# A change to a kernel

A Trainium2 kernel in raw Bass. Each change is traced through the code before it is run; then its result is given, and at the end why.

## The inputs

From the reference program:

~~~python
D_MODEL = 2048
BATCH = 1
SEQ = 256
DEPTH = 2
HEAD_DIM = 128
N_MIX_HEADS = D_MODEL // HEAD_DIM
N_ATTN_HEADS = 3 * N_MIX_HEADS // 4
N_SGU_GROUPS = N_MIX_HEADS - N_ATTN_HEADS
SGU_GROUP = HEAD_DIM
ATTN_WIDTH = N_ATTN_HEADS * HEAD_DIM
SGU_WIDTH = N_SGU_GROUPS * SGU_GROUP
MIX_IN = 3 * ATTN_WIDTH + 2 * SGU_WIDTH
CHUNK = 128
DILATED_BRANCHES = ((128, 1), (512, 4), (2048, 16))
BRANCH_BLOCK = 128
ROPE_THETA = 500000.0
ROPE_DIM = HEAD_DIM // 4
CONV_WIDTH = 3
D_FF = -(-8 * D_MODEL // (3 * 256)) * 256
N_EVEN = (DEPTH + 1) // 2
N_ODD = DEPTH // 2
EPS = 1e-6
kernel_name = "hybrid_dilated_attn_sgu_shortconv_adaln"
_drawn_inputs = setup_inputs
def setup_inputs(seed: int = 0) -> dict:
    key = jax.random.key(seed)
    ks = jax.random.split(key, 20)
    nrm = jax.random.normal
    f32 = jnp.float32
    d = D_MODEL
    x = nrm(ks[0], (BATCH, SEQ, d), f32)
    c = nrm(ks[1], (BATCH, d), f32)
    positions = (jnp.arange(SEQ, dtype=jnp.int32)[None, :]
                 + jax.random.randint(ks[2], (BATCH, 1), 0, 4096, dtype=jnp.int32))
    ada_w = nrm(ks[3], (DEPTH, d, 6 * d), f32) * (0.5 * d ** -0.5)
    ada_b = nrm(ks[4], (DEPTH, 6 * d), f32) * 0.02
    norm_mix = 1.0 + 0.02 * nrm(ks[5], (DEPTH, d), f32)
    norm_ffn = 1.0 + 0.02 * nrm(ks[6], (DEPTH, d), f32)
    ab_w_in = nrm(ks[7], (N_EVEN, d, MIX_IN), f32) * d ** -0.5
    sgu_w = nrm(ks[8], (N_EVEN, N_SGU_GROUPS, CHUNK, CHUNK), f32) * CHUNK ** -0.5
    sgu_b = 1.0 + 0.1 * nrm(ks[9], (N_EVEN, N_SGU_GROUPS, CHUNK), f32)
    ab_w_out = nrm(ks[10], (N_EVEN, ATTN_WIDTH + SGU_WIDTH, d), f32) * (ATTN_WIDTH + SGU_WIDTH) ** -0.5
    conv_w_in = nrm(ks[11], (N_ODD, d, 3 * d), f32) * d ** -0.5
    conv_w = nrm(ks[12], (N_ODD, CONV_WIDTH, d), f32) * CONV_WIDTH ** -0.5
    conv_w_out = nrm(ks[13], (N_ODD, d, d), f32) * d ** -0.5
    ffn_w_gate = nrm(ks[14], (DEPTH, d, D_FF), f32) * d ** -0.5
    ffn_w_up = nrm(ks[15], (DEPTH, d, D_FF), f32) * d ** -0.5
    ffn_w_down = nrm(ks[16], (DEPTH, D_FF, d), f32) * D_FF ** -0.5
    final_norm = 1.0 + 0.02 * nrm(ks[17], (d,), f32)
    return {"x": x, "c": c, "positions": positions, "ada_w": ada_w, "ada_b": ada_b,
            "norm_mix": norm_mix, "norm_ffn": norm_ffn, "ab_w_in": ab_w_in,
            "sgu_w": sgu_w, "sgu_b": sgu_b, "ab_w_out": ab_w_out,
            "conv_w_in": conv_w_in, "conv_w": conv_w, "conv_w_out": conv_w_out,
            "ffn_w_gate": ffn_w_gate, "ffn_w_up": ffn_w_up, "ffn_w_down": ffn_w_down,
            "final_norm": final_norm}
def setup_inputs(seed=0):
    import zlib
    import numpy as np
    out = dict(_drawn_inputs(seed))
    spreads = {}
    factors = {'norm_mix': 4.439, 'norm_ffn': 6.395, 'sgu_b': 4.6, 'final_norm': 2.832}
    for name, (base, spread) in spreads.items():
        noise = np.random.default_rng([zlib.crc32(name.encode()), seed]).standard_normal(out[name].shape)
        drawn = base * np.exp(spread * noise) if base else spread * noise
        out[name] = __import__('jax').numpy.asarray(drawn.astype(out[name].dtype))
    for name, factor in factors.items():
        out[name] = (out[name] * factor).astype(out[name].dtype)
    return out
~~~

## The kernel

This version passes the check below. Parts that the changes do not touch are left out, as marked.

~~~python
from contextlib import ExitStack
import numpy as np
import concourse.bass as bass
from concourse import mybir
F32 = mybir.dt.float32
F32R = mybir.dt.float32r
I32 = mybir.dt.int32
ALU = mybir.AluOpType
ACT = mybir.ActivationFunctionType
AX_X = mybir.AxisListType.X
P = 128
D = 2048
S = 256
KT = D // P
# ... lines 15 to 17 left out
COLS = 512
# ... lines 19 to 32 left out
HIGH = 6
ADA_SLOTS = 6
ADA_COLS = 1024
SH_M, SC_M, G_M, SH_F, SC_F, G_F = range(6)
U_IN, U_OUT, U_F0, U_CI, U_CO, U_F1, U_END = 0, 44, 60, 192, 240, 256, 388
PIECES = 2 * U_END
Q, K, V, SG_U, SG_V = (0, 1, 2), (3, 4, 5), (6, 7, 8), 9, 10
# ... lines 40 to 50 left out
KEPT = {c: n for n, c in enumerate((0, 3, 1, 4, 2, 5, 9, 10))}
# ... lines 52 to 69 left out
GROUP_END[G_CI], GROUP_END[G_F1] = U_CI + 6, U_F1 + 6
# ... lines 71 to 90 left out
ADA = ([(0, SH_M, q) for q in range(4)] + [(0, G_M, n) for n in range(2)]
       + [(0, SH_F, q) for q in range(4)] + [(0, G_F, n) for n in range(2)]
       + [(1, w, n) for w in (SC_M, SH_M, SC_F, G_M, SH_F, G_F) for n in range(2)])
QUARTERS = 4
QUARTER_OF = {j: (k, q) for k, w in ((0, SH_M), (1, SH_F)) for q in range(4) for j in (ADA.index((0, w, q)),)}
GATES = ((0, G_M), (0, G_F), (1, G_M), (1, G_F))
OPS = [(j, k) for j in range(len(ADA)) for k in range(KT)]
ANGLES_AT, TRIG_AT = 3, 5
REDUCE_AT = {9: 1, 17: 2, 25: 3}
def is_row(j):
    return ADA[j][1] in (G_M, G_F)
def halves(j):
    return 1 if j in QUARTER_OF else 2
def cols_done(layer, which, n):
    j = ADA.index((layer, which, n))
    return COLS_BEFORE[j, halves(j) - 1] + 1
def rows_done(layer, which, n):
    return ROWS_BEFORE[ADA.index((layer, which, n)), 1] + 1
def norm_mod(k, layer, which, q):
# ... lines 110 to 116 stand in the diff
            return a0 + (a1 - a0) * (max(u, u0) - u0) // (u1 - u0)
SCORE_UNIT = (32, 33, 34, 35, 36, 37, 39, 40, 41, 42, 43, 44)
U_SG = 45
SCORE_AT = {u: n for n, u in enumerate(SCORE_UNIT)}
QK_TURNS = ((30, 0, 0, 0), (31, 0, 1, 0), (32, 0, 0, 1), (33, 0, 1, 1), (34, 1, 0, 0), (35, 1, 1, 0),
            (36, 1, 0, 1), (37, 1, 1, 1), (38, 2, 0, 0), (39, 2, 1, 0), (40, 2, 0, 1), (41, 2, 1, 1))
QK_TURNS = tuple(sorted(QK_TURNS))
QK_AT = {u: [b for b, q in enumerate(QK_TURNS) if q[0] == u] for u in range(U_SG + 2)}
QK_INDEX = {q[1:]: b for b, q in enumerate(QK_TURNS)}
BOUNDARY = [u + d for u in (U_F0, U_CI, U_F1) for d in (-2, -1, 0, 1)]
ADA_REDUCE = {}
for j in range(QUARTERS, len(ADA)):
    u = next(u for u in range(U_END) if ada_to(u) > OPS.index((j, KT - 1))) + 2
    free = [v for v in range(u, U_END) if v - 4 not in SCORE_UNIT and v not in BOUNDARY and not (is_row(j) and v - 4 in BOUNDARY)]
    ADA_REDUCE[j] = tuple(free[:halves(j)])
F_TURNS = {max(ADA_REDUCE[j][0], U_F0 + q + 1): q for j, (k, q) in QUARTER_OF.items() if k and q}
ADA_AT = {u: [(j, n) for j, at in ADA_REDUCE.items() for n, v in enumerate(at) if v == u] for u in range(U_END)}
REDUCED = [(q, 0) for q in range(QUARTERS)] + [r for u in range(U_END) for r in ADA_AT[u]]
RED_INDEX = {r: n for n, r in enumerate(REDUCED)}
ROWS_BEFORE = {r: sum(is_row(j) for j, n in REDUCED[:i]) for i, r in enumerate(REDUCED)}
COLS_BEFORE = {r: i - ROWS_BEFORE[r] for i, r in enumerate(REDUCED)}
RES = ([(G_OUT + n, n, t, n == 3) for n in range(4) for t in range(2)]
       + [(gate_group(0, 5) + 2 + n, n, t, False) for n in range(4) for t in range(2)]
       + [(gate_group(0, 10) + 2 + n, n, t, n == 3) for n in range(4) for t in range(2)]
       + [(G_CO + n, n, t, n == 3) for n in range(4) for t in range(2)]
       + [(gate_group(1, 5) + 2 + n, n, t, False) for n in range(4) for t in range(2)]
       + [(gate_group(1, 10) + 2 + n, n, t, n == 3) for n in range(4) for t in range(2)])
RES_GATE = ((0, G_M), (0, G_F), (0, G_F), (1, G_M), (1, G_F), (1, G_F))
R_OUT, R_F0, R_CO, R_F1 = 0, 8, 24, 32
BY_VE = [sum(r[3] for r in RES[:i]) for i in range(len(RES) + 1)]
# ... lines 147 to 154 stand in the diff
    done = [is_row(j) for v in range(u + 1) for j, n in ADA_AT[v]]
    return sum(done), len(done) - sum(done)
def heads_by(u):
    return sum(v + 4 <= u for v in SCORE_UNIT)
def acc_bank(g, t):
    return 2 * (g % 2) + t
def mod_column(layer, which, n):
    return 6 * KT * layer + KT * which + n
def decoder_kernel(nc, x_in, c_col, pos, ada_w, ada_b, g_mix, g_ffn, w_in, sgu_w, sgu_b, w_out,
                   conv_in, conv_w, conv_out, ff_gate, ff_up, ff_down, g_fin, freq_in, ident_in,
                   mask_in, out):
    with ExitStack() as ctx:
        def sb(name, shape, dt=F32):
            return ctx.enter_context(nc.sbuf_tensor(name, shape, dt))
        def sems(names):
            return [ctx.enter_context(nc.semaphore(n)) for n in names.split()]
        ARENA = 68
        sb("arena", [P, ARENA * 256])
# ... lines 173 to 175 left out
        xns = [at("xn0", 52, [3, COLS])] + 4 * [at("xn", 0, [3, COLS])]
        hfs = [at("hf0", 58, [3, COLS])] + 4 * [at("hf", 6, [3, COLS])]
        kept = at("kept", 0, [len(KEPT), 2, COLS])
        mixed = at("mixed", 0, [KT, 2 * S], F32R)
# ... lines 180 to 200 left out
        h = sb("h", [P, KT, 2 * S], F32R)
        final = nc.alloc_sbuf_tensor_at("final", [P, 8, COLS], F32, offset=nc.sbuf_base - KT * 2 * S * 4)
# ... lines 203 to 213 left out
        mod = sb("mod", [P, 12 * KT])
        adab = sb("adab", [P, 12 * KT])
        gain = sb("gain", [P, 4, KT])
        gsc = sb("gsc", [P, KT])
        cact = sb("cact", [P, KT])
        cwt = sb("cwt", [P, 3, KT])
# ... lines 220 to 234 left out
        ps = ctx.enter_context(nc.psum_tensor("ps", [P, 8, COLS], F32))
        Q_BANK, S_BANK, P_BANK, O_BANK, ADA_BANK = 4, 5, 6, 7, 7
# ... lines 237 to 243 left out
        ada_step, ada_init, red_done, mod_done, row_done = sems("ada_step ada_init red_done mod_done row_done")
# ... lines 245 to 249 left out
        xn_ready, turned, hf_ready, hf_ve, h_hi, h_ready = sems("xn_ready turned hf_ready hf_ve h_hi h_ready")
        front_hi, front_ready = sems("front_hi front_ready")
        rope_step, rope_ready, qk_turned, qk_copied = sems("rope_step rope_ready qk_turned qk_copied")
        sc_done, sc_used, mx_done, nmx_ready, e_done, rden_done, p_ready = sems(
            "sc_done sc_used mx_done nmx_ready e_done rden_done p_ready")
        pt_done, pt_copied, o_done, o_hi, o_ready = sems("pt_done pt_copied o_done o_hi o_ready")
        seeded, cols_summed = sems("seeded cols_summed")
        gelu_ready, mix_done, gated_ready, sg_turned, sg_hi, sg_ready = sems(
            "gelu_ready mix_done gated_ready sg_turned sg_hi sg_ready")
        y_turned, tap0, tap1, conv_ready = sems("y_turned tap0 tap1 conv_ready")
        gb_turned, cv_ready, cv_hi, cv_done = sems("gb_turned cv_ready cv_hi cv_done")
        act_turned, act_hi, act_ready = sems("act_turned act_hi act_ready")
        gained, out_ready, out_act = sems("gained out_ready out_act")
        N_CONST = 10
        def consumed(engine, v):
            if v in CLOSING:
                engine.wait_ge(acc_done[1], CLOSING[v] + 1)
            else:
                engine.wait_ge(piece_used, USED_TO[v + 1])
        def summed(engine, a):
# ... lines 270 to 279 stand in the diff
            t, q = TURNS[k][i]
            return h[:, 4 * q + m0:4 * q + m1, S * low + P * t:S * low + P * t + P]
        def columns_of(v, j):
            layer, which, n = ADA[j]
            return v[:, :].rearrange("p (w f) -> p w f", f=KT)[:, which:which + 2, 4 * n:4 * n + 4]
        def half_columns(v, j, n):
            layer, which, q = ADA[j]
            col = mod_column(layer, which, 8 * q + 4 * n)
            return v[:, col:col + 4]
        def row_columns(j, n):
            first = ADA_COLS * ADA[j][2] + COLS * n
            return slice(first, first + COLS)
        def kept_of(c, t):
            return kept[:, KEPT[c], t, :] if c in KEPT else vtok[:, t, COLS * (c - 6):COLS * (c - 5)]
        def fkept_of(c, w):
            return fkept[:, 2 * (2 - c) + w] if c < 3 else fkept3[:, w]
        def whole(engine, c):
            for t in range(2):
                freed(engine, LAST[c], t)
        def freed(engine, g, t):
            engine.wait_ge(acc_free[acc_bank(g, t)], g // 2 + 1)
# ... lines 301 to 345 left out
        def _(sp):
# ... lines 347 to 368 left out
            for a in range(ADA_SLOTS, KT):
# ... lines 370 to 372 left out
            for u in range(U_END):
# ... lines 374 to 378 left out
                if u == U_F1 + 8:
# ... lines 380 to 389 left out
        def _(pool):
# ... lines 391 to 416 left out
            for u in range(U_F0):
# ... lines 418 to 428 left out
        def _(sa):
# ... lines 430 to 439 left out
            def row_high_part(u):
                for j, n in ADA_AT.get(u + 1, ()):
                    if is_row(j):
                        gate = GATES.index(ADA[j][:2])
# ... lines 444 to 446 left out
                        summed(sa, OPS.index((j, KT - 1)))
# ... lines 448 to 474 left out
                sa.wait_ge(ms_ready, 2 * k + t + 1)
                nc.scalar.activation(std[:, t:t + 1], ms[:, t:t + 1], ACT.Sqrt, bias=eps[:, 0:1], scale=1.0 / D)\
                    .then_inc(std_ready, 1)
            def norm_xn(k, i):
                t, q = TURNS[k][i]
                sa.wait_ge(rstd_ready, 2 * k + t + 1)
                if i >= 3:
                    sa.wait_ge(turned, 8 * k + i - 2)
                nc.scalar.activation(xns[k][:, i % 3, :], x[:, t, COLS * q:COLS * q + COLS], ACT.Identity,
                                     scale=rstd[:, t:t + 1]).then_inc(xn_ready, 1)
            def norm_scaled(k, i, layer, sh, blocks=range(4)):
                t, q = TURNS[k][i]
                sa.wait_ge(turned, 8 * k + i + 1)
                sa.wait_ge(gsc_ready, norm_gain(k, q))
                sa.wait_ge(mod_done, norm_mod(k, layer, sh, q))
                if 8 * k + i >= 3:
                    sa.wait_ge(h_ready, 8 * k + i - 2)
                for m in blocks:
                    f = 4 * q + m
                    col = mod_column(layer, sh, f)
                    nc.scalar.activation(hfs[k][:, i % 3, P * m:P * m + P], ps[:, TURN_BANKS[k][i % len(TURN_BANKS[k])], P * m:P * m + P], ACT.Identity,
                                         bias=mod[:, col:col + 1], scale=gsc[:, f:f + 1]).then_inc(hf_ready, 1)
            def norm_hi(k, i):
                scaled(sa, k, i)
                nc.scalar.activation(h_of(k, i, 0, 4, 0), hf_of(k, i, 0, 4), ACT.Copy).then_inc(h_hi, 1)
            def norm_front(k, i, layer, sh):
# ... lines 501 to 508 stand in the diff
                if m is not None:
                    sa.wait_ge(o_done, m + 1)
                    nc.scalar.activation(mixed[:, m, 0:S], ps[:, O_BANK, 0:S], ACT.Copy).then_inc(o_hi, 1)
            def norm_quarter(q):
                for i in (2 * q, 2 * q + 1):
                    if q:
                        norm_scaled(0, i, 0, SH_M)
                        norm_hi(0, i)
                    else:
                        norm_front(0, i, 0, SH_M)
                for i in (2 * q + 3, 2 * q + 4):
                    if i < 8:
                        norm_xn(0, i)
            def keep_visit(v, t):
                if v not in BEFORE or v in SEEDED:
                    evict(kept_of(VISITS[v][0], t), v, t)
                if v + 2 < G_OUT and v + 2 in SEEDED:
                    seed(kept_of(VISITS[v + 2][0], t), v + 2, t, BEFORE[v + 2])
            def norm(k, layer, sh, u):
                nc.scalar.activation(warm[:, k - 1:k], eps[:, 1:2], ACT.Sqrt)
                hi_next(u - 2, 0)
                hi_next(u - 2, 1)
                square(NORM_RES[k] + 6)
# ... lines 532 to 542 stand in the diff
                hi_next(u + 1, 0)
                hi_next(u + 1, 1)
                norm_later(k, layer, sh, 2)
            def norm_later(k, layer, sh, q):
                for i in (2 * q, 2 * q + 1):
                    if i + 2 < 8:
                        norm_xn(k, i + 2)
                    norm_scaled(k, i, layer, sh)
            def norm_first(u):
                nc.scalar.activation(warm[:, 0:1], eps[:, 1:2], ACT.Sqrt)
                hi_next(u - 2, 0)
                hi_next(u - 2, 1)
                square(NORM_RES[1] + 6)
# ... lines 556 to 566 stand in the diff
                for half in HALVES:
                    nd, nu = len(half), 8 * len(half)
                    silu_at, prod_at, turn_at = chunk_frames(f, half)
                    for n in range(nu + 4 * nd):
                        if u0 + (2 if f else 0) <= u + n < u0 + FEED_UNITS - 2:
                            hi_next(u + n, 0)
                            if n in silu_at:
                                c = silu_at[n]
                                for t in range(2):
                                    if c:
                                        freed(sa, gate_group(f, c - 1) + 1, t)
                                    evict(silu[:, t, :], gate_group(f, c), t, ACT.Silu)
                            if f == 0 and u == u0 and n < 8 * F_VISITED:
                                for t in range(2):
                                    if n < 6 * F_VISITED:
                                        k, c, w = F_UNITS[n]
                                        evict(fkept_of(c, w)[:, t, :], G_F0 + n, t)
                                    if 2 * F_VISITED <= n + 2 < 8 * F_VISITED:
# ... lines 585 to 587 left out
                            if f and u + n == u0 + 3:
                                norm_later(3, 1, SH_F, 3)
                            if u + n in F_TURNS:
                                q = F_TURNS[u + n]
                                for i in (2 * q, 2 * q + 1):
                                    norm_scaled(1, i, 0, SH_F)
                                for i in (2 * q + 3, 2 * q + 4):
                                    if i < 8:
                                        norm_xn(1, i)
# ... lines 597 to 625 left out
            for i in range(3):
                norm_xn(0, i)
# ... lines 628 to 632 left out
            for n in range(U_SG + 2):
                v = VISIT_AT.get(n)
                hi_next(n, 0)
                for t in range(2):
                    if v is not None:
# ... lines 638 to 651 left out
                if m is not None:
                    sa.wait_ge(rden_done, m + 1)
                    for q, (a, b) in enumerate(((0, P), (P, 3 * P))):
                        nc.scalar.activation(prob[:, m % 2, a:b], prob[:, m % 2, a:b], ACT.Identity,
# ... lines 656 to 664 left out
                if m is not None:
# ... lines 666 to 671 left out
                if m is not None:
# ... lines 673 to 693 left out
            norm_first(U_F0)
            feed(0, U_F0)
            norm(2, 1, SH_M, U_CI)
            for n in range(2, 51):
                u, g = U_CI + n, G_CI + n // 4
# ... lines 699 to 711 left out
                if n == 3:
                    norm_later(2, 1, SH_M, 3)
                if i < 4 and step in (9, 10):
# ... lines 715 to 718 left out
                    for m in range(2):
                        k = 2 * b + m
                        nc.scalar.activation(taps[:, k % 4, :], ps[:, 4 + b % 2, S * m:S * m + S], ACT.Identity,
# ... lines 722 to 736 left out
            norm(3, 1, SH_F, U_F1)
            feed(1, U_F1)
# ... lines 739 to 743 left out
            for n in range(2):
                sa.wait_ge(gained, 3 + n + 1)
                nc.scalar.activation(final[:, 4 + n, :], final[:, 4 + n, :], ACT.Identity, scale=rstd[:, 1:2]).then_inc(out_act, 1)
        @block.vector
        def _(ve):
# ... lines 749 to 757 left out
            def ada_op(a):
# ... lines 759 to 773 left out
                else:
                    if k:
                        ve.wait_ge(ada_step, KT * j + k)
                    nc.vector.scalar_tensor_tensor(out=to, in0=src, scalar=c, in1=to, op0=ALU.mult, op1=ALU.add)\
                        .then_inc(ada_step, 1)
            def ada_ops(u):
                for a in range(ada_to(u - 1), ada_to(u)):
                    ada_op(a)
# ... lines 782 to 824 left out
                ve.wait_ge(std_ready, 2 * k + t + 1)
                nc.vector.reciprocal(rstd[:, t:t + 1], std[:, t:t + 1]).then_inc(rstd_ready, 1)
            def low_part(k, i, m0, m1):
                nc.vector.tensor_tensor(h_of(k, i, m0, m1, 1), hf_of(k, i, m0, m1), h_of(k, i, m0, m1, 0).bitcast(F32),
                                        ALU.subtract).then_inc(front_ready if m1 == 2 else h_ready, 1)
            def norm_lo(k, i):
                if k:
                    scaled(ve, k, i)
                    nc.vector.tensor_copy(h_of(k, i, 0, 4, 0), hf_of(k, i, 0, 4)).then_inc(h_hi, 1)
                ve.wait_ge(h_hi, 8 * k + i + 1)
                low_part(k, i, 0, 4)
            def norm_scaled(k, i, layer, sh, blocks):
                t, q = TURNS[k][i]
                ve.wait_ge(turned, 8 * k + i + 1)
                ve.wait_ge(gsc_ready, norm_gain(k, q))
                ve.wait_ge(mod_done, norm_mod(k, layer, sh, q))
                for m in blocks:
                    f = 4 * q + m
                    col = mod_column(layer, sh, f)
                    nc.vector.tensor_scalar(hfs[k][:, i % 3, P * m:P * m + P],
                                            ps[:, TURN_BANKS[k][i % len(TURN_BANKS[k])], P * m:P * m + P],
                                            gsc[:, f:f + 1], mod[:, col:col + 1], ALU.mult, ALU.add).then_inc(hf_ve, 1)
            def norm_front(k, i, layer, sh):
                if k:
                    norm_scaled(k, i, layer, sh, range(2))
                    scaled(ve, k, i, 2)
# ... lines 851 to 860 stand in the diff
                scale_gain(layer, sh + 1, 0, of)
                scale_gain(layer, sh + 1, 1, of)
                lo_next(u - 2, 0)
                residual(NORM_RES[k] + 6)
                mean(k, 0)
                inverse(k, 0)
                lo_next(u - 2, 1)
                norm_front(k, 0, layer, sh)
                residual(NORM_RES[k] + 7)
                lo_next(u - 1, 0)
                mean(k, 1)
                inverse(k, 1)
                lo_next(u - 1, 1)
                norm_front(k, 1, layer, sh)
                lo_next(u, 0)
# ... lines 876 to 886 stand in the diff
            def residual(r):
                g, n, t, on_ve = RES[r]
                layer, which = RES_GATE[r // 8]
                ve.wait_ge(acc_done[t], g + 1)
                ve.wait_ge(row_done, rows_done(layer, which, n // 2))
                if r >= 2 and RES[r - 2][3]:
                    ve.wait_ge(x_ve, BY_VE[r - 1])
                elif r >= 2:
                    ve.wait_ge(x_pool, BY_POOL[r - 1])
                nc.vector.tensor_tensor(tmp[:, r % 2, :], ps[:, acc_bank(g, t), :], grow[:, COLS * n:COLS * n + COLS],
                                        ALU.mult).then_inc(acc_free[acc_bank(g, t)], 1)
                if on_ve:
                    freed(ve, g, t)
                    ve.wait_ge(x_pool, BY_POOL[r])
                    xs = x[:, t, COLS * n:COLS * n + COLS]
                    nc.vector.tensor_tensor(xs, xs, tmp[:, r % 2, :], ALU.add).then_inc(x_ve, 1)
            def norm_first(u):
                lo_next(u - 2, 0)
                residual(NORM_RES[1] + 6)
                mean(1, 0)
                inverse(1, 0)
                lo_next(u - 2, 1)
                norm_front(1, 0, 0, SH_F)
                residual(NORM_RES[1] + 7)
                lo_next(u - 1, 0)
                mean(1, 1)
# ... lines 913 to 920 stand in the diff
                    nd, nu = len(half), 8 * len(half)
                    silu_at, prod_at, turn_at = chunk_frames(f, half)
                    for n in range(nu + 4 * nd):
                        if u0 + (2 if f else 0) <= u + n < u0 + FEED_UNITS - 2:
                            lo_next(u + n, 0)
                            if n in prod_at:
                                c = prod_at[n]
                                g = gate_group(f, c) + 1
                                for t in range(2):
                                    e = 2 * (CHUNKS * f + c) + t
                                    freed(ve, g - 1, t)
                                    if e >= 2:
                                        ve.wait_ge(act_turned, e - 1)
                                    ve.wait_ge(acc_done[t], g + 1)
                                    nc.vector.tensor_tensor(prod[:, t, :], ps[:, acc_bank(g, t), :], silu[:, t, :],
                                                            ALU.mult).then_inc(acc_free[acc_bank(g, t)], 1)
                            if n >= nu and (n - nu) % nd == nd - 1:
                                r = (R_F0, R_F1)[f] + (8 if half[0] else 0) + 2 * ((n - nu) // nd)
# ... lines 939 to 946 stand in the diff
                                    k = 4 * (c - half[0])
                                    ve.wait_ge(act_hi, 2 * (CHUNKS * f + c) + t + 1)
                                    nc.vector.tensor_tensor(act[:, k:k + 4, S + P * t:S + P * t + P],
                                                            ps[:, 4 + t, :].rearrange("p (m t) -> p m t", m=4),
                                                            act[:, k:k + 4, P * t:P * t + P].bitcast(F32), ALU.subtract)\
                                        .then_inc(act_ready, 1)
                            keep_mod(u + n)
                            ada_ops(u + n)
                            if u + n in F_TURNS:
                                norm_lo(1, 2 * F_TURNS[u + n])
                                norm_lo(1, 2 * F_TURNS[u + n] + 1)
                    u += nu + 4 * nd
            def head_lo(n):
                m = SCORE_AT.get(n - 4)
                if m is not None:
                    ve.wait_ge(o_hi, m + 1)
                    nc.vector.tensor_tensor(mixed[:, m, S:2 * S], ps[:, O_BANK, 0:S], mixed[:, m, 0:S].bitcast(F32),
# ... lines 964 to 970 left out
            def angle(n, ins):
                ins.then_inc(ang_step, 1)
# ... lines 973 to 988 left out
            for a in range(KT):
# ... lines 990 to 1004 left out
            for n in range(U_SG + 2):
                m = SCORE_AT.get(n - 1)
                if m is not None:
# ... lines 1008 to 1010 left out
                if m is not None:
# ... lines 1012 to 1048 left out
                ada_ops(n)
# ... lines 1050 to 1052 left out
            for n in range(U_SG + 2 - U_OUT, 14):
# ... lines 1054 to 1057 left out
                        residual(R_OUT + 2 * m + 1)
                lo_next(U_OUT + n, 1)
                head_lo(U_OUT + n)
                keep_mod(U_OUT + n)
                ada_ops(U_OUT + n)
            norm_first(U_F0)
            feed(0, U_F0)
            norm(2, 1, SH_M, 1, U_CI)
            for n in range(2, 51):
                u, g = U_CI + n, G_CI + n // 4
                i, step = n // 12, n % 12
                lo_next(u, 0)
                if i < 4 and step == 7:
                    for t in range(2):
                        ve.wait_ge(acc_done[t], g + 1)
                        freed(ve, g - 1, t)
                        if i:
                            ve.wait_ge(y_turned, 2 * i)
# ... lines 1076 to 1083 stand in the diff
                        for m in range(2):
                            k = 2 * b + m
                            if d == 1:
                                ve.wait_ge(tap0, 2 * b + 2)
                            else:
                                ve.wait_ge(tap1, k + 1)
                            nc.vector.scalar_tensor_tensor(
                                out=taps[:, k % 4, d:S], in0=ps[:, 4 + b % 2, S * m:S * m + S - d],
                                scalar=cwt[:, 2 - d, k:k + 1], in1=taps[:, k % 4, d:S], op0=ALU.mult, op1=ALU.add)\
                                .then_inc((tap1, conv_ready)[d - 1], 1)
                if i and step == 1:
                    for p in range(2):
                        b = 2 * (i - 1) + p
                        ve.wait_ge(gb_turned, b + 1)
                        ve.wait_ge(conv_ready, 2 * b + 2)
                        nc.vector.tensor_tensor(convd[:, 2 * p:2 * p + 2, :],
                                                ps[:, 6 - 2 * p, :].rearrange("p (m t) -> p m t", m=2),
# ... lines 1101 to 1108 left out
                ada_ops(u)
            for n in range(3, 14):
# ... lines 1111 to 1116 left out
                ada_ops(U_CO + n)
            norm(3, 1, SH_F, 3, U_F1)
            feed(1, U_F1)
# ... lines 1120 to 1148 left out
        def _(pe):
            def half_unit(u, g, t, first, last, of, k0, half):
# ... lines 1151 to 1155 left out
                for k in range(2):
# ... lines 1157 to 1162 left out
                    ins = nc.tensor.matmul(to, low, whi[v % HIGH][:, k, :], start=False, stop=end, skip_group_check=on)
                if last and half == 1:
                    ins.then_inc(acc_done[t], 1)
                elif t == 1:
                    ins.then_inc(piece_used, 1)
            def begin(g, t):
                if g in SEEDED:
                    pe.wait_ge(seeded, 2 * SEEDED.index(g) + t + 1)
                elif g >= 2:
                    freed(pe, g - 2, t)
            def unit(u, g, n, nu, of, ready=None, value=None, k0=None):
                by_tokens = ((0, 0), (1, 0), (0, 1), (1, 1))
                by_pieces = ((0, 0), (0, 1), (1, 0), (1, 1))
                for half, t in by_tokens if n == nu - 1 else by_pieces:
                        if n == 0 and half == 0:
                            begin(g, t)
                        if ready is front_ready:
                            pe.wait_ge((h_ready if half else front_ready), value(t))
                        elif ready is not None and half == 0:
                            pe.wait_ge(ready, value(t))
                        half_unit(u, g, t, n == 0 and g not in SEEDED, n == nu - 1, of, 4 * n if k0 is None else k0, half)
            def tokens_unit(u, g, t, n, nu, of, k0=None, between=None, front=None):
                if n == 0:
                    begin(g, t)
                for half in range(2):
                    if front is not None:
                        pe.wait_ge((front_ready, h_ready)[half], (2 * front + t, 8 * front + t)[half] + 1)
                    half_unit(u, g, t, n == 0, n == nu - 1, of, 4 * n if k0 is None else k0, half)
                    if half == 0 and between is not None:
# ... lines 1192 to 1196 left out
            def ready_sums(j, n):
                summed(pe, OPS.index((j, KT - 1)))
# ... lines 1199 to 1203 left out
            def reduce_cols(j):
                pe.wait_ge(ones_ready, 1)
                sums = ready_sums(j, 0)
                for n in range(8):
                    ins = nc.tensor.matmul(ps[:, ADA_BANK, COLS - 8 + n:COLS - 7 + n], sums[:, P * n:P * n + P],
                                           ones_r[:, 0:1].bitcast(F32), start=True, stop=True)
                ins.then_inc(red_done, 1)
            def turn_cols(j, n):
                sums = ready_sums(j, n)
                for m in range(4):
                    col = COLS * n + P * m
                    ins = turn(ps[:, ADA_BANK, P * m:P * m + P], sums[:, col:col + P])
                ins.then_inc(red_done, 1)
# ... lines 1217 to 1222 left out
                                 start=False, stop=True).then_inc(red_done, 1)
            def idle_work(n):
                pe.wait_ge(ones_ready, 1)
                for _ in range(n):
                    nc.tensor.matmul(ps[:, acc_bank(1, 1), :].rearrange("p (m q) -> p m q", m=4), ones_r[:, :],
                                     ones_r[:, :].unsqueeze(1).to_broadcast([P, 4, P]), start=True, stop=True)
            def reduce_ada(u):
                for j, n in ADA_AT[u]:
                    if heads_by(u):
                        pe.wait_ge(o_ready, min(HEADS, heads_by(u)))
                    if is_row(j):
                        reduce_row(j, n)
                    elif j in QUARTER_OF:
                        reduce_cols(j)
                    else:
                        turn_cols(j, n)
            def turn(to, src):
                return nc.tensor.transpose(to, src, ident[:, :])
            def norm_turn(k, i):
                pe.wait_ge(xn_ready, 8 * k + i + 1)
                banks = TURN_BANKS[k]
                if i >= len(banks):
                    scaled(pe, k, i - len(banks))
                for m in range(4):
                    ins = turn(ps[:, banks[i % len(banks)], P * m:P * m + P], xns[k][:, i % 3, P * m:P * m + P])
                ins.then_inc(turned, 1)
            def norm_units(k, u, g):
                tokens_unit(u, g, 0, 0, 4, h, front=k)
                tokens_unit(u + 1, g + 1, 0, 0, 4, h, None, (k, 1))
                tokens_unit(u, g, 1, 0, 4, h, None, (k, 2), k)
                tokens_unit(u + 1, g + 1, 1, 0, 4, h, None, (k, 3))
                for n in range(2, 8):
                    q = n // 2
                    if n in (2, 4):
                        norm_turn(k, n + 2)
                        norm_turn(k, n + 3)
                    unit(u + n, g + n % 2, q, 4, h, None if n % 2 else h_ready, lambda t: 8 * k + 2 * q + t + 1)
                    reduce_ada(u + n)
            def feed(f, u0):
                u = u0
                for half in HALVES:
                    nd, nu = len(half), 8 * len(half)
                    silu_at, prod_at, turn_at = chunk_frames(f, half)
                    for n in range(nu + 4 * nd):
                        if f == 0 and u == u0 and n < 8 * F_VISITED:
                            k, c, w = F_UNITS[n]
                            if n == 0:
                                tokens_unit(u0, G_F0, 0, 0, 1, h, front=1)
                                tokens_unit(u0 + 1, G_F0 + 1, 0, 0, 1, h, None, (1, 1))
                                tokens_unit(u0, G_F0, 1, 0, 1, h, front=1)
                                tokens_unit(u0 + 1, G_F0 + 1, 1, 0, 1, h)
                            elif n > 1:
                                unit(u0 + n, G_F0 + n, 0, 1, h, h_ready, lambda t: 8 + 2 * k + t + 1, 4 * k)
                        elif u + n >= u0 + 8:
# ... lines 1277 to 1289 left out
                        if f == 0 or u + n >= u0 + 8:
# ... lines 1291 to 1293 left out
                            if n in turn_at:
                                c = turn_at[n]
                                for t in range(2):
# ... lines 1297 to 1300 left out
                                    for m in range(4):
                                        ins = turn(ps[:, 4 + t, P * m:P * m + P], prod[:, t, P * m:P * m + P])
                                    ins.then_inc(act_turned, 1)
                            reduce_ada(u + n)
                    u += nu + 4 * nd
            def out_unit(n):
# ... lines 1307 to 1312 left out
                unit(U_OUT + n, G_OUT + m, ks.index(k), 4, mixed, ready, lambda t: value, 4 * k)
            def heads_out(n):
                m = SCORE_AT.get(n - 4)
                if m is not None:
# ... lines 1317 to 1330 left out
            for k in range(7, 11):
                summed(pe, OPS.index((0, k)))
                idle_work(3)
            norm_turn(0, 0)
            for k in range(12, 15):
                summed(pe, OPS.index((0, k)))
# ... lines 1337 to 1340 left out
            for n in range(U_SG + 2):
                if n < 44:
                    v, c, k = IN_UNITS[n]
                    ks = VISITS[v][1]
                    unit(n, v, ks.index(k), len(ks), h, (h_ready if k else front_ready) if n == FIRST_OF[k] else None,
# ... lines 1346 to 1352 left out
                for b in QK_AT[n]:
# ... lines 1354 to 1359 left out
                    for m in range(2):
                        for t in range(2):
                            col = P * (2 * p + m)
                            ins = turn(ps[:, Q_BANK, S * m + P * t:S * m + P * t + P], kept[:, KEPT[(Q, K)[kind][i]], t, col:col + P])
                    ins.then_inc(qk_turned, 1)
                m = SCORE_AT.get(n)
                if m is not None:
# ... lines 1367 to 1374 left out
                if m is not None:
# ... lines 1376 to 1378 left out
                    for q in range(3):
                        ins = turn(ps[:, P_BANK, P * q:P * q + P], prob[:, m % 2, P * q:P * q + P])
                    ins.then_inc(pt_done, 1)
                heads_out(n)
                if n == U_SG:
# ... lines 1384 to 1387 left out
                    for t in range(2):
                        for g in range(GROUPS):
                            cols = slice(P * g, P * g + P)
                            ins = nc.tensor.matmul(ps[:, S_BANK - t, cols], wst[:, g, :], kept[:, KEPT[SG_V], t, cols],
                                                   start=True, stop=True)
                        ins.then_inc(mix_done, 1)
                if n == U_SG + 1:
                    pe.wait_ge(gated_ready, 2 * GROUPS)
                    for p in range(2):
                        for m in range(2):
                            for t in range(2):
                                col = P * (2 * p + m)
                                ins = turn(ps[:, S_BANK - p, S * m + P * t:S * m + P * t + P], gated[:, t, col:col + P])
                        ins.then_inc(sg_turned, 1)
# ... lines 1402 to 1407 left out
            feed(0, U_F0)
            norm_units(2, U_CI, G_CI)
            for n in range(8, 50):
                u = U_CI + n
# ... lines 1412 to 1416 left out
                if i < 4 and step in (9, 10):
# ... lines 1418 to 1424 left out
                    for m in range(2):
                        for t in range(2):
                            col = P * (2 * p + m)
                            ins = turn(ps[:, 4 + p, S * m + P * t:S * m + P * t + P], yt[:, t, col:col + P])
                    ins.then_inc(y_turned, 1)
                if i and step == 1:
                    freed(pe, G_CI + 3 * i - 1, 0)
                    freed(pe, G_CI + 3 * i - 1, 1)
                    for p in range(2):
# ... lines 1434 to 1438 left out
                        for m in range(2):
                            for t in range(2):
                                col = P * (2 * p + m)
                                ins = turn(ps[:, 6 - 2 * p, S * m + P * t:S * m + P * t + P], gb[:, t, col:col + P])
                        ins.then_inc(gb_turned, 1)
# ... lines 1444 to 1451 left out
            norm_units(3, U_F1, G_F1)
            feed(1, U_F1)
# ... lines 1454 to 1498 left out
~~~

## The check

Each version is built for the chip and then run in the instruction-level simulator with its race detector on. The run must end, and the outputs must be finite and agree with the reference within bounds. A version can fail by a data race, a semaphore race, a deadlock, NaN or inf, wrong values, a read of memory that it has not written, or a refusal by the build. The simulator fills memory that was never written with NaN and refuses most reads of bytes that still belong to an earlier tile.

## Change 1, to the kernel above

~~~diff
--- before.py
+++ after.py
@@ -110,7 +110,7 @@
     return cols_done(layer, which, q // 2 if k > 1 else q)
 def norm_gain(k, q):
     return 8 + 2 * (k - 2) + q // 2 + 1 if k > 1 else 4 * k + q + 1
-ADA_PACE = ((-1, KT), (8, 32), (16, 48), (24, 64), (33, 80), (42, 93), (50, 108), (U_F0 - 1, 124), (U_F0 + 19, 160), (U_F0 + 42, 192), (U_F1 + 14, 384), (U_END, 384))
+ADA_PACE = ((-1, KT), (8, 32), (16, 48), (24, 64), (33, 80), (42, 93), (50, 108), (U_F0 - 1, 124), (U_F0 + 19, 160), (U_F0 + 42, 192), (U_CI - 3, 284), (U_CI + 3, 286), (U_F1 - 3, 362), (U_F1 + 3, 364), (U_F1 + 24, 384), (U_END, 384))
 def ada_to(u):
     for (u0, a0), (u1, a1) in zip(ADA_PACE, ADA_PACE[1:]):
         if u <= u1:
@@ -147,8 +147,11 @@
 BY_POOL = [i - BY_VE[i] for i in range(len(RES) + 1)]
 NORM_RES = (None, R_OUT, R_F0 + 8, R_CO, R_F1 + 8)
 NORM_OF = {r: k for k in range(1, 5) for r in range(NORM_RES[k], NORM_RES[k] + 8)}
-SCALED_VE = [(k, i) for k in (1, 2, 3) for i in (0, 1)]
-SCALED_SA = [(k, i) for k in range(4) for i in range(8) if (k, i) not in SCALED_VE]
+SHARED = [(k, i) for k in (1, 2, 3) for i in (0, 1)]
+BY_SA = {}
+for _k in range(4):
+    for _i in range(8):
+        BY_SA[_k, _i] = max(BY_SA.values(), default=0) + (2 if (_k, _i) in SHARED else 4)
 TURN_BANKS = ((4, 5, 6), (4, 5, 6), (4, 5, 6), (4, 5, 6))
 TURNS = 5 * [[(t, q) for q in range(4) for t in range(2)]]
 def reduced_by(u):
@@ -270,10 +273,12 @@
             j, k = OPS[a]
             engine.wait_ge(ada_step, KT * j + k + 1)
         def scaled(engine, k, i, blocks=4):
-            if (k, i) in SCALED_VE:
-                engine.wait_ge(hf_ve, 4 * SCALED_VE.index((k, i)) + blocks)
+            if (k, i) in SHARED:
+                engine.wait_ge(hf_ve, 2 * SHARED.index((k, i)) + 2)
+                if blocks == 4:
+                    engine.wait_ge(hf_ready, BY_SA[k, i])
             else:
-                engine.wait_ge(hf_ready, 4 * SCALED_SA.index((k, i)) + blocks)
+                engine.wait_ge(hf_ready, BY_SA[k, i] - 4 + blocks)
         def hf_of(k, i, m0, m1):
             return hfs[k][:, i % 3, P * m0:P * m1].rearrange("p (m t) -> p m t", m=m1 - m0)
         def h_of(k, i, m0, m1, low):
@@ -501,8 +506,13 @@
                 norm_scaled(k, i, layer, sh, range(2))
                 scaled(sa, k, i, 2)
                 nc.scalar.activation(h_of(k, i, 0, 2, 0), hf_of(k, i, 0, 2), ACT.Copy).then_inc(front_hi, 1)
+                norm_back(k, i, layer, sh)
+            def norm_back(k, i, layer, sh):
                 norm_scaled(k, i, layer, sh, range(2, 4))
-                scaled(sa, k, i)
+                if k:
+                    sa.wait_ge(hf_ready, BY_SA[k, i])
+                else:
+                    scaled(sa, k, i)
                 nc.scalar.activation(h_of(k, i, 2, 4, 0), hf_of(k, i, 2, 4), ACT.Copy).then_inc(h_hi, 1)
             def head_hi(n):
                 m = SCORE_AT.get(n - 4)
@@ -532,11 +542,14 @@
                 norm_std(k, 0)
                 norm_xn(k, 0)
                 hi_next(u - 1, 0)
+                norm_back(k, 0, layer, sh)
                 hi_next(u - 1, 1)
                 square(NORM_RES[k] + 7)
                 norm_std(k, 1)
-                for i in range(1, 4):
-                    norm_xn(k, i)
+                norm_xn(k, 1)
+                norm_xn(k, 2)
+                norm_back(k, 1, layer, sh)
+                norm_xn(k, 3)
                 hi_next(u, 0)
                 hi_next(u, 1)
                 norm_later(k, layer, sh, 1)
@@ -556,11 +569,14 @@
                 norm_std(1, 0)
                 norm_xn(1, 0)
                 hi_next(u - 1, 0)
+                norm_back(1, 0, 0, SH_F)
                 hi_next(u - 1, 1)
                 square(NORM_RES[1] + 7)
                 norm_std(1, 1)
                 norm_xn(1, 1)
-                for i in range(2, 5):
+                norm_xn(1, 2)
+                norm_back(1, 1, 0, SH_F)
+                for i in range(3, 5):
                     norm_xn(1, i)
             def feed(f, u0):
                 u = u0
@@ -851,10 +867,6 @@
                     nc.vector.tensor_copy(h_of(k, i, 0, 2, 0), hf_of(k, i, 0, 2)).then_inc(front_hi, 1)
                 ve.wait_ge(front_hi, 2 * k + i + 1)
                 low_part(k, i, 0, 2)
-                if k:
-                    norm_scaled(k, i, layer, sh, range(2, 4))
-                    scaled(ve, k, i)
-                    nc.vector.tensor_copy(h_of(k, i, 2, 4, 0), hf_of(k, i, 2, 4)).then_inc(h_hi, 1)
                 ve.wait_ge(h_hi, 8 * k + i + 1)
                 low_part(k, i, 2, 4)
             def norm(k, layer, sh, of, u):
@@ -876,11 +888,11 @@
                 lo_next(u, 1)
                 norm_lo(k, 2)
                 norm_lo(k, 3)
-                for d in (-2, -1, 0):
-                    ada_ops(u + d)
                 lo_next(u + 1, 0)
                 lo_next(u + 1, 1)
-                ada_ops(u + 1)
+                norm_later(k, 2)
+                for d in (-2, -1, 0, 1):
+                    ada_ops(u + d)
             def norm_later(k, q):
                 norm_lo(k, 2 * q)
                 norm_lo(k, 2 * q + 1)
@@ -913,8 +925,6 @@
                 inverse(1, 1)
                 lo_next(u - 1, 1)
                 norm_front(1, 1, 0, SH_F)
-                ada_ops(u - 2)
-                ada_ops(u - 1)
             def feed(f, u0):
                 u = u0
                 for half in HALVES:
@@ -939,8 +949,11 @@
                                 residual(r)
                                 residual(r + 1)
                             lo_next(u + n, 1)
-                            if f and u + n in (u0 + 2, u0 + 4):
-                                norm_later(3, (u + n - u0) // 2 + 1)
+                            if f and u + n == u0 + 4:
+                                norm_later(3, 3)
+                            if f == 0 and u + n == u0:
+                                ada_ops(u0 - 2)
+                                ada_ops(u0 - 1)
                             if n in turn_at:
                                 c = turn_at[n]
                                 for t in range(2):
@@ -1076,8 +1089,8 @@
                         nc.vector.tensor_tensor(yt[:, t, :], ps[:, acc_bank(g, t), :], gc[:, t, :], ALU.mult)\
                             .then_inc(acc_free[acc_bank(g, t)], 1)
                 lo_next(u, 1)
-                if n in (2, 4):
-                    norm_later(2, n // 2 + 1)
+                if n == 4:
+                    norm_later(2, 3)
                 if i < 4 and step in (9, 10):
                     b = 2 * i + step - 9
                     for d in (1, 2):
~~~

### Trace

1. The hunks, in order.
 - `ADA_PACE` gets new knots around `U_CI` and `U_F1`. This moves ada ops and `ADA_REDUCE`.
 - `SCALED_VE`/`SCALED_SA` become `SHARED` and the cumulative `BY_SA`. This touches targets of `hf_ready` and `hf_ve`.
 - `scaled` waits on both counters for a shared turn.
 - ScalarE `norm_back` is split off. It touches the `hf` slots, `h`, PSUM banks 4 and 5, `hf_ready` and `h_hi`.
 - ScalarE `norm` and `norm_first` call `norm_back(k, 0)` and `norm_back(k, 1)`, and reorder `norm_xn`.
 - VectorE `norm_front` loses blocks 2 and 3 and their `h_hi` increment.
 - VectorE `norm` and `norm_first` move `norm_later(k, 2)` and several `ada_ops`.
 - VectorE `feed` and the conv loop drop the old `norm_later` of q = 2 and place `ada_ops(u0 - 2)` and `ada_ops(u0 - 1)`.

2. Pace: are mods still ready in time? `U_CI` is 192 and `U_F1` is 256. The knots are (189, 284), (195, 286), (253, 362), (259, 364), (280, 384). Layer 1 SH_M is j = 14, 15 and ends at op 255. From (102, 192) to (189, 284) the slope is 92/87, so `ada_to` reaches 256 at u = 163 and the reduction follows at about 165, before 192. Layer 1 SH_F is j = 20, 21 and ends at op 351. `286 + 76*(u-195)//58` reaches 352 at u = 246, so it reduces at 248 and 249, before `BOUNDARY` 254. Layer 1 G_M ends at op 319, reached at u = 221, ahead of `U_CO` = 240. Layer 1 G_F ends at op 383, reached at 280, with reduction from 282. Its first residual follows the first half of the feed's gate and up units. The pace closes on these numbers.

3. Counts of `hf_ready`. `BY_SA` is 4, 8, ..., 32 for k = 0, then 34, 36, 40, ..., 60 for k = 1, then 62, 64, 68, ... for k = 2. ScalarE issues two activations for each shared turn (`range(2, 4)`) and four for the others, in increasing i. The last, (3, 7), is 116 = 128 - 12. `hf_ve` gains two per shared turn, matching `2 * SHARED.index((k, i)) + 2`. With `blocks == 2` VectorE waits only for its own two. For k = 0 the wait is `BY_SA - 4 + blocks`, as ScalarE does blocks 0 and 1 first. The counts close.

4. Is `h_hi` still unambiguous with ScalarE incrementing for (k, 0), (k, 1) and VectorE for i >= 2? ScalarE's increment for (k, 0) follows `sa.wait_ge(turned, 8 * k + i + 1)`. That turn is issued by PE after matmuls that needed all eight `h_ready` of norm k-1, hence after VectorE's last increment. VectorE increments for (k, 2) only after waiting for 8k + 2. Each target is met by one set of increments. Closed.

5. Slot reuse in `hf`. Turn (k, 0) uses slot 0, last used by (k-1, 6), which is `h_ready` 8k - 1. The direct wait `h_ready >= 8 * k + i - 2` gives only 8k - 2. Does ScalarE overwrite bytes VectorE still reads? The `turned` wait covers it: PE issues that turn after units whose matmuls waited for h_ready 8k. The same path orders the write of `h` blocks 2 and 3 behind old matmuls, since the Trainium skill (TensorE page) says MATMULs start and complete in program order. Closed.

6. Can the new order hang? ScalarE in `norm`: `norm_xn(k, 0)`, `hi_next(u - 1, 0)`, `norm_back(k, 0)`, `hi_next(u - 1, 1)`, square, std, `norm_xn(k, 1)`, `norm_xn(k, 2)`, `norm_back(k, 1)`, `norm_xn(k, 3)`. For k = 2, `norm_back(2, 0)` needs `turned` 17, which needs only `xn_ready` 17. VectorE then meets `h_hi` 17, makes `h_ready` 17 and continues to `lo_next(u - 1, 0)`. `norm_back(2, 1)` needs `turned` 18. PE is given this turn as `(k, 1)` inside unit u + 1, after the first half of token block 0; that needs the high part made by `hi_next(u - 1, 0)`, already before it on ScalarE. `norm_xn(2, 3)` needs `turned` 17. No cycle appears in the printed lines. The bodies of `hi_next` and `between` are left out.

7. VectorE's `norm_later(k, 2)` now stands before `ada_ops(u + d)`. It needs `hf_ready` for (k, 4) and (k, 5). ScalarE makes them in its last call of `norm`. PE's `norm_turn(k, 4)` at n = 2 precedes `reduce_ada(u + 2)`, so it does not wait for the delayed ada ops. Around `U_CI` the pace has two ops in six units, so the delay holds back few ada slots. In `norm_first` the ops of units 58 and 59, between three and four, now come after `lo_next(60, 0)` and `lo_next(60, 1)`. Whether SP's piece loads are queued behind ada slots there depends on left-out lines. q = 3 is handled once each, at `n == 4` and at `u0 + 4`, after ScalarE's call at 3. Nothing is run twice.

8. PE's reuse of the turn banks. `norm_turn(k, 3)` writes bank 4 again and calls `scaled(pe, k, 0)`, which waits for both `hf_ve` and `hf_ready`. So the next writer is ordered behind both readers.

9. What orders the two readers of one bank? For k = 1, i = 0 the turn fills bank 4, all 128 partitions, columns 0 to 511. VectorE runs `norm_scaled(k, i, layer, sh, range(2))`, reading `ps[:, 4, 0:256]` in two instructions. ScalarE runs `norm_scaled(k, i, layer, sh, range(2, 4))`, reading `ps[:, 4, 256:512]`. VectorE's waits are `turned` 9, `gsc_ready` and `mod_done`. ScalarE's are the same three plus `h_ready` 6, long met. ScalarE waits for no `hf_ve` or `front_hi`, and VectorE's first wait on ScalarE's block, `ve.wait_ge(h_hi, 9)`, comes after its own reads.

10. Do other waits separate them by accident? In `norm_first` ScalarE does `hi_next(59, 0)` after `norm_xn(1, 0)`, while VectorE has only `lo_next(58, 1)` before `norm_front`. Neither carries a visible edge from one engine's bank read to the other's. The turn by PE takes time after `xn_ready`, so both engines may be parked on `turned` 9 and released together. For (k, 1) the bank is 5 and ScalarE has only `norm_xn(1, 2)` between. Six shared turns offer this.

11. Does disjointness of columns excuse it? The Trainium skill (PSUM page) says any two different engines on one bank and quadrant at once raise PSUM_COLLISION, reads against reads and disjoint columns included, with wrong data in the readers. The conv code keeps to that rule: ScalarE reads both m halves of bank `4 + b % 2`, and VectorE's d = 1 step waits `tap0 >= 2 * b + 2` for both, though m = 0 needs only its own tap. The old front kept all four blocks of k >= 1 on VectorE, so it had no such pair. The diff creates one. Each SBUF half goes to distinct bytes, so the fault is in PSUM alone.

12. Weighing: counts, mod timing and slot reuse close, and no hang shows in printed lines. The unordered VectorE and ScalarE reads of bank 4 (and 5) remain, met first at norm 1, (1, 0). The forecast is a PSUM bank conflict. The doubt is whether the detector counts two reads and whether they overlap in simulated time.

Verdict before the run: it fails with a data race (chance of passing: 23 in 100).

### Result

The version failed with a data race.

~~~text
PsumBankConflict: PSUM bank conflict (core 0): Activation READ(ps) and the earlier DVE READ(ps) both use PSUM bank 4, partitions 0-31, and nothing orders them: the earlier instruction is DVE instruction #383 and engine Activation is only synchronized with DVE instructions through #381.
Prior Instruction I-7373 : DVE TensorScalarPtr wait:S[mod_done]>=5 out=[dt.float32@hf_52_set:[[1536, 128], [1, 128]]] in=[dt.float32@ps_set+2048:[[4096, 128], [1, 128]], dt.float32@gsc_set:[[16, 128], [1, 1]], dt.float32@mod_set+48:[[192, 128], [1, 1]]] op0=AluOpType.mult reverse0=False op1=AluOpType.add reverse1=False apply_transpose=False is_tensor_scalar_addr=False is_scalar_tensor_tensor=False is_tensor_tensor_scan=False negate_second_output=False  update:S[hf_ve]++1
Current Instruction I-3561 : ACT Activation wait:S[h_ready]>=6 out=[dt.float32@hf_52_set+256:[[1536, 128], [1, 128]]] in=[dt.float32@ps_set+2304:[[4096, 128], [1, 128]], dt.float32@mod_set+50:[[192, 128], [1, 1]], dt.float32@gsc_set+2:[[16, 128], [1, 1]], 0] func=ActivationFunctionType.Identity  update:S[hf_ready]++1
~~~

## Trying a fix

Step 9 found it: the DVE read is block 0 (`ps_set+2048`, `mod_set+48`) of turn (1, 0), the Activation read block 2 (`ps_set+2304`, `mod_set+50`), both in bank 4. `norm_back` needs a wait on `hf_ve` before its reads, for all six shared turns.

~~~diff
--- before.py
+++ after.py
@@ -509,4 +509,6 @@
                 norm_back(k, i, layer, sh)
             def norm_back(k, i, layer, sh):
+                if k:
+                    scaled(sa, k, i, 2)
                 norm_scaled(k, i, layer, sh, range(2, 4))
                 if k:
~~~

For `k` from 1 to 3, `scaled(sa, k, i, 2)` waits for both VectorE reads of the turn, so banks 4 and 5 have one reader at a time. VectorE reaches those reads without needing that turn's `norm_back`, so no cycle appears, and only VectorE increments `hf_ve`, in order. The remaining risk is a later fault that the first stop hid, such as a deadlock through the moved `ada_ops` and left-out piece waits. Chance of passing: 80 in 100.

The patched version passed the check.

The run confirms that the wait in `norm_back` orders the paired reads and ends without deadlock in the simulator; the patched version was not run on a chip. It cures the fault. Given up is the overlap of the two engines' scaling reads in the six shared turns; ScalarE still scales and copies blocks 2 and 3. No run tested the new `ADA_PACE` knots or the moved `ada_ops` alone.

## Why change 1 failed

The deciding rule is the Trainium skill's (PSUM page): two different engines on one bank and quadrant must be ordered, reads and disjoint columns included. Before the change, VectorE scaled all four blocks of the front turns for `k` of 1 and above, so those reads all came from one engine. A chip would be harmed whenever the reads overlap: the page reports PSUM_COLLISION and wrong data for colliding readers.

The trace in hindsight. The forecast before the first run was right. Step 9 decided it, with steps 10 and 11 excluding accidental order and the disjoint-column excuse. The result settles step 12's doubt "whether the detector counts two reads".

Step 5 is false for k = 1: "slot 0, last used by (k-1, 6)". `hfs[0]` is `hf0` at 58 and `hfs[1]` is `hf` at 6, so norm 0 did not use those bytes as its `hf` slots; its argument fits k = 2 and 3.

Step 7 is loose in "between three and four": `ada_to` gives 120, 122 and 124 at 57, 58 and 59, so exactly four ops.

Step 6 rests on the left-out `hi_next` and `between` bodies, step 7 on SP's left-out loop. The patch adds a wait to the ScalarE order of step 6 and leaves the VectorE order of step 7 alone; the patched version ran to its end in the simulator.

To carry over. When a change splits the work on one PSUM bank between two of TensorE, VectorE and ScalarE, check that semaphore waits order the two engines' accesses, or that the accesses lie in different banks or in different 32-partition quadrants of the bank; disjoint columns and read-only access do not excuse the pair.
